# A change to a kernel

A Trainium2 kernel in Tile. Each change is traced through the code before it is run; then its result is given, and at the end why.

## The inputs

From the reference program:

~~~python
D_MODEL = 1024
BATCH = 1
SEQ = 1024
DEPTH = 2
GRID_W = 64
CTX_LEN = 256
N_MIXERS = 2
N_A = (DEPTH + N_MIXERS - 1) // N_MIXERS
N_B = DEPTH // N_MIXERS
LAST_CTX_READER = (DEPTH - 1) - ((DEPTH - 1) % N_MIXERS)
ALPHA = (2 * DEPTH) ** 0.25
BETA = (8 * DEPTH) ** -0.25
GLA_HEADS = 4
GLA_DK = D_MODEL // 2
GLA_DV = D_MODEL
GLA_DK_HEAD = GLA_DK // GLA_HEADS
GLA_DV_HEAD = GLA_DV // GLA_HEADS
GLA_RANK = 16
GLA_GATE_NORM = 16.0
GLA_CHUNK = GRID_W
GLA_Q_SCALE = GLA_DK_HEAD ** -0.5
GLA_CTX_COLS = GLA_DK + GLA_DV + 2 * GLA_RANK
GLA_IN = GLA_CTX_COLS + GLA_DK + GLA_DV
GM_WIDTH = 3 * D_MODEL
GM_GROUPS = 4
GM_CHUNK = 128
GM_ROWS_PER_CHUNK = GM_CHUNK // GRID_W
FFN_HIDDEN = -(-8 * D_MODEL // (3 * 256)) * 256
kernel_name = 'hybrid_gla_gmlp_prefix_dit'
_drawn_inputs = setup_inputs
def setup_inputs(seed: int = 0) -> dict:
    key = jax.random.key(seed)
    ks = jax.random.split(key, 24)
    D = D_MODEL
    def nrm(k, shape, s):
        return jax.random.normal(k, shape, jnp.float32) * s
    return {
        'x': nrm(ks[0], (BATCH, SEQ, D), 1.0),
        'c': nrm(ks[1], (BATCH, D), 1.0),
        'ctx': nrm(ks[2], (BATCH, CTX_LEN, D), 1.0),
        'c_ctx': nrm(ks[3], (D,), 1.0),
        'mod_w': nrm(ks[4], (DEPTH, D, 6 * D), 0.5 * D ** -0.5),
        'mod_b': nrm(ks[5], (DEPTH, 6 * D), 0.02),
        'ln_g': 1.0 + nrm(ks[6], (DEPTH, 2, D), 0.02),
        'ln_b': nrm(ks[7], (DEPTH, 2, D), 0.02),
        'gla_w_in': nrm(ks[8], (N_A, D, GLA_IN), D ** -0.5),
        'gla_w_decay': nrm(ks[9], (N_A, 2, GLA_RANK, GLA_DK), GLA_RANK ** -0.5),
        'gla_b_decay': 1.0 + nrm(ks[10], (N_A, 2, GLA_DK), 0.1),
        'gla_norm_g': 1.0 + nrm(ks[11], (N_A, GLA_DV_HEAD), 0.02),
        'gla_w_out': nrm(ks[12], (N_A, GLA_DV, D), BETA * GLA_DV ** -0.5),
        'gm_w_in': nrm(ks[13], (N_B, D, 2 * GM_WIDTH), D ** -0.5),
        'gm_ln_g': 1.0 + nrm(ks[14], (N_B, GM_WIDTH), 0.02),
        'gm_ln_b': nrm(ks[15], (N_B, GM_WIDTH), 0.02),
        'gm_w_s': nrm(ks[16], (N_B, GM_GROUPS, GM_CHUNK, GM_CHUNK), GM_CHUNK ** -0.5),
        'gm_b_s': 1.0 + nrm(ks[17], (N_B, GM_CHUNK, GM_GROUPS), 0.02),
        'gm_w_out': nrm(ks[18], (N_B, GM_WIDTH, D), BETA * GM_WIDTH ** -0.5),
        'ffn_w_gate': nrm(ks[19], (DEPTH, D, FFN_HIDDEN), D ** -0.5),
        'ffn_w_up': nrm(ks[20], (DEPTH, D, FFN_HIDDEN), D ** -0.5),
        'ffn_w_down': nrm(ks[21], (DEPTH, FFN_HIDDEN, D), BETA * FFN_HIDDEN ** -0.5),
    }
def setup_inputs(seed=0):
    import zlib
    import numpy as np
    out = dict(_drawn_inputs(seed))
    spreads = {}
    factors = {'ctx': 6.738,
     'c_ctx': 8.0,
     'mod_b': 4.215,
     'gla_w_decay': 4.64,
     'gla_b_decay': 8.0,
     'gla_norm_g': 39.487,
     'gm_ln_g': 47.88,
     'gm_ln_b': 50.073,
     'gm_b_s': 51.106}
    for name, (base, spread) in spreads.items():
        noise = np.random.default_rng([zlib.crc32(name.encode()), seed]).standard_normal(out[name].shape)
        drawn = base * np.exp(spread * noise) if base else spread * noise
        out[name] = __import__('jax').numpy.asarray(drawn.astype(out[name].dtype))
    for name, factor in factors.items():
        out[name] = (out[name] * factor).astype(out[name].dtype)
    return out
~~~

## The kernel

This version passes the check below. Parts that the changes do not touch are left out, as marked.

~~~python
import math
from contextlib import ExitStack
import concourse.bass as bass
import concourse.tile as tile
from concourse import mybir
from concourse._compat import with_exitstack
F32 = mybir.dt.float32
F32R = mybir.dt.float32r
U32 = mybir.dt.uint32
NOSYNC = mybir.DependencyInfo(mybir.DependencyClass.NoSync, mybir.DependencyReason.DATA)
AF = mybir.ActivationFunctionType
ALU = mybir.AluOpType
P = 128
D = 1024
NF = D // P
T = 1024
NT = T // P
LC = 256
NH = 4
# ... lines 20 to 24 left out
HID = 2816
NHID = HID // P
GMW = 3072
NGM = GMW // P
# ... lines 29 to 38 left out
BG = 2
EARLY = 4
BGR = 2
FBG = 2
VDEL = 2
OPEN = 1
LATE = 2
# ... lines 46 to 54 stand in the diff
def backbone(
    ctx: ExitStack,
    tc: tile.TileContext,
    x, c, ctx_in, c_ctx, mod_w, mod_b, ln_g, ln_b,
    gla_w_in, gla_w_decay, gla_b_decay, gla_norm_g, gla_w_out,
    gm_w_in, gm_ln_g, gm_ln_b, gm_w_s, gm_b_s, gm_w_out,
    ffn_w_gate, ffn_w_up, ffn_w_down,
    cst, tri, msk,
    out,
):
    nc = tc.nc
    V = nc.vector
    S = nc.scalar
    G = nc.gpsimd
# ... lines 69 to 71 left out
    rp = ctx.enter_context(tc.tile_pool(name="rp", bufs=6))
# ... lines 73 to 81 left out
    def nm(s):
        cnt[0] += 1
        return f"{s}_{cnt[0]}"
    def R(shape=(P, D), dt=F32):
        return rp.tile(list(shape), dt, tag="r", name=nm("raw"))
    def W(shape, dt=F32R):
        return wp.tile(list(shape), dt, tag="w", name=nm("w"))
    def Z(shape=(P, D), dt=F32, name="z"):
        return zp.tile(list(shape), dt, tag="z", name=nm(name))
    def SS(shape=(P, 512), dt=F32, name="s"):
        return sp.tile(list(shape), dt, tag="s", name=nm(name))
    def KK(shape=(P, P), dt=F32, name="k"):
        return kp.tile(list(shape), dt, tag="k", name=nm(name))
    def TT(n=8, name="t"):
        return tpool.tile([P, n], F32, tag="t", name=nm(name))
    def PM(shape=(P, 512)):
        return pm.tile(list(shape), F32, tag="pm", name=nm("pm"))
    def PA(shape=(P, 512)):
        return pa.tile(list(shape), F32, tag="pa", name=nm("pa"))
    def f32(ap):
        return ap.bitcast(F32)
    def sub_lo(lo, src, hi):
        V.tensor_tensor(out=lo, in0=src, in1=f32(hi), op=ALU.subtract)
    def mm3(ps, lhs, rhs, first, last):
        nc.tensor.matmul(ps, lhsT=lhs[0], rhs=rhs[0], start=first, stop=False)
        nc.tensor.matmul(ps, lhsT=lhs[0], rhs=rhs[1], start=False, stop=False)
        nc.tensor.matmul(ps, lhsT=lhs[1], rhs=rhs[0], start=False, stop=last)
    def mmf(ps, lhsT, rhs, first=True, last=True):
        nc.tensor.matmul(ps, lhsT=lhsT, rhs=rhs, start=first, stop=last)
# ... lines 111 to 120 left out
    ident = cst_t[:, 0:P]
# ... lines 122 to 125 left out
    ps = PA()
    nc.tensor.transpose(ps[:, 0:34], vec0[0:34, :], ident[0:34, 0:34])
    S.activation(cols0[:, 0:16].rearrange("p (f w) -> p f w", w=2),
                 ps[:, 0:16].rearrange("p (w f) -> p f w", w=2), AF.Silu)
# ... lines 130 to 132 left out
    def ada_acc(i, n):
        acc = Z(name="ada")
        brow = R()
        nc.sync.dma_start(brow[0:1, :], mod_b[i:i + 1, n * D:(n + 1) * D])
        for kt in range(NF):
            sc = cols0[:, 2 * kt:2 * kt + 1]
            raw = R()
            nc.sync.dma_start(raw, mod_w[i, kt * P:(kt + 1) * P, n * D:(n + 1) * D])
            if kt == 0:
                V.tensor_scalar(acc, raw, sc, None, op0=ALU.mult)
                V.tensor_tensor(out=acc[0:1, :], in0=acc[0:1, :], in1=brow[0:1, :], op=ALU.add)
            else:
                V.scalar_tensor_tensor(acc, raw, sc, acc, op0=ALU.mult, op1=ALU.add)
            if kt < NF - 1:
                yield
        return acc
    box = {}
    pending = []
    def background(steps):
        for _ in range(steps):
            if not pending:
                return
            try:
                next(pending[0])
            except StopIteration:
                pending.pop(0)
    def ada_col(acc, dst):
        ps = PA()
        for f in range(NF):
            mmf(ps[:, f:f + 1], acc[:, f * P:(f + 1) * P], ones[:, 0:1])
        V.tensor_copy(dst, ps[:, 0:NF])
    def ada_row(key, i, n):
        acc = yield from ada_acc(i, n)
        d = dr.tile([1, D], F32, name="row_" + key)
        for hh in range(2):
            sl = slice(hh * 512, (hh + 1) * 512)
            ps = PA()
            mmf(ps, ones, acc[:, sl])
            row = SS(name="grow")
            S.copy(row[0:1, :], ps[0:1, :])
            nc.sync.dma_start(d[:, sl], row[0:1, :])
        box[key] = d[0, :]
        yield
    def col_tile(name):
        return cp.tile([P, NF], F32, name=name)
    def next_cols(key, i, s, li, n_sh, n_sc):
        Sc, Bc = col_tile("S" + key), col_tile("B" + key)
        ada_col((yield from ada_acc(li, n_sh)), Bc)
        yield
        ada_col((yield from ada_acc(li, n_sc)), Sc)
        V.tensor_scalar(Sc, Sc, 1.0, None, op0=ALU.add)
        t = TT(name="lb")
        o = 48 + (i * 2 + s) * 8
        V.tensor_tensor(out=t[:, 0:NF], in0=cols1[:, o:o + 8], in1=Sc, op=ALU.mult)
        V.tensor_tensor(out=Bc, in0=Bc, in1=t[:, 0:NF], op=ALU.add)
        V.scalar_tensor_tensor(Sc, Sc, -0.5, cols1[:, 32 + o:40 + o], op0=ALU.mult, op1=ALU.mult)
        box[key] = (Sc, Bc)
# ... lines 190 to 194 left out
        for kt in range(NF):
# ... lines 196 to 207 left out
        ps = PA((P, NF, 2))
# ... lines 209 to 222 left out
    ps = PA()
# ... lines 224 to 227 left out
    def make_a(src, Sc, Bc, dst, n):
        w = n * P
        for f in range(NF):
# ... lines 231 to 235 left out
            hi, lo = dst(f)
# ... lines 237 to 246 left out
    def a_dst2(tp):
        half, o = tp // 2, (tp % 2) * 256
        return lambda f: tuple(A[half][p][f // 2][:, f % 2, o:o + 256] for p in range(2))
    def load2(src, tp):
        ts = []
# ... lines 252 to 270 left out
    def w_col(w, c0):
        raw = R((P, NF, P))
        nc.sync.dma_start(raw, w[:, c0:c0 + P].rearrange("(k p) c -> p k c", p=P))
        hi, lo = W((P, NF, P)), W((P, NF, P))
# ... lines 275 to 277 left out
    def w_blk(w, c0):
        his, los = [], []
        for g in range(2):
# ... lines 281 to 283 left out
            hi, lo = W((P, 4, 256)), W((P, 4, 256))
# ... lines 285 to 289 left out
    def w_down(w, j, grow, after=None, early=False):
        raw = Z(name="wraw") if early else R()
        load = nc.sync.dma_start(raw, w[j * P:(j + 1) * P, :])
        if early:
            queue_after(load, after)
        G.tensor_tensor(out=raw, in0=raw, in1=grow, op=ALU.mult)
        hi, lo = Z(dt=F32R, name="wd"), Z(dt=F32R, name="wd") if early else W((P, D))
# ... lines 297 to 304 left out
        for kt in range(NF):
            mm3(ps, [w[0][:, kt, :], w[1][:, kt, :]], rhs(kt), kt == 0, kt == NF - 1)
    def proj_tok(ps, wb, lhs):
        for kt in range(NF):
# ... lines 309 to 332 left out
        tc.add_manual_dep(pre.ins, after.ins.name, NOSYNC, reason="table set")
# ... lines 334 to 338 left out
    raw = R((P, NF, 32))
# ... lines 340 to 348 left out
        V.tensor_tensor(out=dst[64:96, :], in0=ps[64:96, :], in1=f32(dst[64:96, :]), op=ALU.subtract)
# ... lines 350 to 353 left out
    for half in range(2):
        ps = PM()
# ... lines 356 to 373 left out
    raw = R()
# ... lines 375 to 381 left out
    KQ = {}
    def qk_proj(c0, scale, key, half, ctile=None):
        tiles = KQ.setdefault(key, [None] * 4)
        for q in range(2):
            tiles[half * 2 + q] = Z((P, NH, 256), name=key)
        for h in range(NH):
# ... lines 388 to 390 left out
            for q in range(2):
                dst = tiles[half * 2 + q][:, h, :]
                src = ps[:, q * 256:(q + 1) * 256]
# ... lines 394 to 403 left out
        for vb in range(NH):
# ... lines 405 to 426 left out
    for _ in qk_proj(0, 1.0, "k", 1, kc):
        background(BG)
    ps = PM((P, LC))
    proj_col(ps, wa_v, ac_rhs)
    stack(ASC, ps, LC)
    for _ in v_proj(1, True):
        background(BG)
    def gates(d, stk, o):
        ps = PM()
# ... lines 436 to 438 left out
        after_set(S.activation(u, u, AF.Exp, scale=-1.0), expln)
        S.activation(u, u, AF.Ln, bias=1.0)
        V.scalar_tensor_tensor(u, ps, 0.0, u, op0=ALU.min, op1=ALU.subtract)
        g = Z((P, 2, 512), F32R, "g")
        S.copy(g[:, 0, :], u)
        G.tensor_tensor(out=g[:, 1, :], in0=u, in1=f32(g[:, 0, :]), op=ALU.subtract)
        return g
    def cums(ps, g, h, tmat):
        nc.tensor.matmul(ps, lhsT=g[:, 0, h * P:(h + 1) * P], rhs=tmat, start=True, stop=False)
        nc.tensor.matmul(ps, lhsT=g[:, 1, h * P:(h + 1) * P], rhs=tmat, start=False, stop=True)
# ... lines 449 to 459 left out
    def back_step(t):
        def put(new):
            Sb[t - 1] = new
        def load():
            vt = Z(name="vt")
            nc.sync.dma_start(vt, v_d[t * P:(t + 1) * P, :])
            return lambda h: vt[:, h * 256:(h + 1) * 256]
        return dict(d=1, stk=AS, o=t * P, old=lambda: Sb[t], put=put, v=load,
                    k=lambda h0, h1: kq("k", t, h0, h1))
    def chain(steps):
        def decay(s):
            s["g"] = gates(s["d"], s["stk"], s["o"])
        def keys(s):
            tmat, s["e0"], s["dl"] = ((TFK, 2, 1), (TBK, 0, 128))[s["d"]]
            E = s["E"] = Z((P, 4, 256), name="E")
# ... lines 475 to 490 left out
        def state(s):
            old, new, E = s["old"](), Z((P, NH, 256), name="S"), s["E"]
# ... lines 493 to 512 left out
    def rstd(ss, n, scale, eps, sqrt=False):
        v = TT(name="var")[:, 0:n]
        V.tensor_scalar(v, ss, scale, eps, op0=ALU.mult, op1=ALU.add)
# ... lines 516 to 528 left out
        V.scalar_tensor_tensor(y, w, 3.0, y, op0=ALU.subtract, op1=ALU.mult)
# ... lines 530 to 540 left out
    def stage1(n):
# ... lines 542 to 547 left out
        E = W((P, 8, P), F32)
# ... lines 549 to 554 left out
        V.tensor_tensor(out=Q[:, 1:4:2, :], in0=E[:, 1:4:2, :], in1=kh.to_broadcast([P, 2, P]), op=ALU.mult)
        V.tensor_tensor(out=Q[:, 4:6, :], in0=E[:, 4:6, :], in1=qh.to_broadcast([P, 2, P]), op=ALU.mult)
        G.tensor_tensor(out=Q[:, 6:7, :], in0=E[:, 6:7, :], in1=kh, op=ALU.mult)
        heads[n] = {"E": E, "Q": Q}
    def stage2(n):
# ... lines 560 to 564 left out
        nc.tensor.transpose(px[:, 2, :], Q[:, 3, :], ident)
        X = hd["X"] = KK(name="X")
        V.tensor_tensor(out=X, in0=px[:, 0, :], in1=diag2, op=ALU.mult)
        V.copy_predicated(X, msk_t, px[:, 1, :])
        kT = hd["kT"] = KK(name="kT")
        S.copy(kT, px[:, 2, :])
    def stage3(n):
        t, h = divmod(n, NH)
        hd, tk = heads.pop(n), tok[t]
        St.setdefault(0, S_ctx[0])
        if h == 0:
            tk["ssq"] = TT(name="ssq")
            if t < NT - 1:
                St[t + 1] = Z((P, NH, 256), name="S")
        if h % 2 == 0:
            tk["po"] = PA((P, 2, 256))
# ... lines 581 to 586 left out
        if t < NT - 1:
            pst = PA((P, 256))
            mmf(pst, hd["kT"], vh)
            V.scalar_tensor_tensor(St[t + 1][:, h, :], St[t][:, h, :], hd["E"][:, 2, P - 1:P], pst,
                                   op0=ALU.mult, op1=ALU.add)
        junk = SS((P, 256), name="junk")
        S.activation(junk, oh, AF.Square, accum_out=tk["ssq"][:, h:h + 1])
# ... lines 594 to 599 left out
    def row_tile(src, scale, after=None):
        row = Z(name="row")
        if scale == 1.0:
            queue_after(nc.sync.dma_start(row, src.partition_broadcast(P)), after)
            return row
        raw = R()
        nc.sync.dma_start(raw, src.partition_broadcast(P))
        queue_after(S.activation(row, raw, AF.Copy, scale=scale), after)
        return row
    def og_weights(fs, early=False):
        return [w_down(gla_w_out[0], f, box["g1t"], None, early) for f in fs]
    def og_lhs(fs, hl):
        for f in fs:
            hl.append([Z((P, T), F32R, "ogT") for _ in range(2)])
        for half in range(2):
            for f, h in zip(fs, hl):
                ps = PM()
                for q in range(4):
                    nc.tensor.transpose(ps[:, q * P:(q + 1) * P], OG[half * 4 + q][:, f * P:(f + 1) * P], ident)
                sl = slice(half * 512, (half + 1) * 512)
                col = norm_col[:, f % 2:f % 2 + 1]
                S.activation(h[0][:, sl], ps, AF.Copy, scale=col)
                V.scalar_tensor_tensor(h[1][:, sl], ps, col, f32(h[0][:, sl]), op0=ALU.mult, op1=ALU.subtract)
                yield
    def og_ops(fs):
        hl = []
        wds = box["wd0"] if fs[0] == 0 else og_weights(fs)
        return (lambda j, t: [hl[j][p][:, t * P:(t + 1) * P] for p in range(2)], wds, fs[0] == 0), og_lhs(fs, hl)
    og = {}
    def forward():
        stage0(0)
        for n in range(NS + 2):
            if n == NS - FR:
                box["g1t"] = row_tile(box["g1"], 1.0)
                box["wd0"] = []
            if n + FB in (NS, NS + FS):
                box["wd0"] += og_weights([len(box["wd0"])], True)
            if n == NS - 1:
                og["first"], og["steps"] = og_ops(OGB[0])
            if n >= NS + 2 - len(OGB[0]):
                next(og["steps"])
# ... lines 641 to 652 left out
            yield
    steps = ([ctx_step(1, 0), ctx_step(1, 1), ctx_step(0, 0), ctx_step(0, 1)]
             + [back_step(t) for t in range(NT - 1, 0, -1)])
    slots = chain(steps)
    fwd = forward()
    done, item = 0, 0
    for work in (qk_proj(CTX_COLS, Q_SCALE, "q", 1), qk_proj(0, 1.0, "k", 0), v_proj(0, False),
                 qk_proj(CTX_COLS, Q_SCALE, "q", 0)):
        for _ in work:
# ... lines 662 to 665 left out
            if item > 20 - LEADF:
                next(fwd)
            while done < (len(steps) + 3) * item // 20:
                next(slots, None)
# ... lines 670 to 672 left out
    for _ in fwd:
        pass
    DT0, DT1, MT = PM, PA, PA
    def down_tok(t, lhs, wds):
        res = []
        for ch in range(2):
# ... lines 679 to 682 left out
            res.append(ps)
        return res
    def add_acc(acc, pss):
        for ch in range(2):
            sl = slice(ch * 512, (ch + 1) * 512)
            V.tensor_tensor(out=acc[:, sl], in0=acc[:, sl], in1=pss[ch], op=ALU.add)
    def stats_tok(acc):
        st = kp.tile([P, 2, 6], F32, tag="st", name=nm("st"))
        for ch in range(2):
            V.bn_stats(out=st[:, ch, :], in_=acc[:, ch * 512:(ch + 1) * 512])
# ... lines 693 to 751 stand in the diff
        yield split(a22)
# ... lines 753 to 858 stand in the diff
            mean, y = stats_tok(a)
            if t in NV:
                V.tensor_scalar(a, a, mean, y, op0=ALU.subtract, op1=ALU.mult)
                return
            my = TT(name="my")[:, 0:1]
            V.scalar_tensor_tensor(my, mean, -1.0, y, op0=ALU.mult, op1=ALU.mult)
# ... lines 865 to 871 stand in the diff
    def finish_out(after):
        grow, brow = row_tile(ln_g[1, 1], -0.5, after), row_tile(ln_b[1, 1], 1.0, after)
        def norm(a, t):
            mean, y = stats_tok(a)
            cuts = 2 if t == NT - 1 else 1
            for n in range(cuts):
                w = D // cuts
                sl = slice(n * w, (n + 1) * w)
                V.scalar_tensor_tensor(a[:, sl], a[:, sl], mean, grow[:, sl], op0=ALU.subtract, op1=ALU.mult)
                V.scalar_tensor_tensor(a[:, sl], a[:, sl], y, brow[:, sl], op0=ALU.mult, op1=ALU.add)
                nc.sync.dma_start(out[0, t * P:(t + 1) * P, sl], a[:, sl])
        return norm, lambda half: iter(())
    def last_block(run, js, finish, units):
        run(js, range(4), True)
        first = finish(0)
        for n, t in enumerate(range(4, NT)):
            next(first, None)
            if n == 0:
                next(units, None)
            run(js, [t], True)
        for _ in first:
# ... lines 893 to 900 stand in the diff
        for _ in units:
            pass
    def residual(i, s, xn_d):
        def start(after):
            grow = row_tile(ln_g[i, s], -0.5 * ALPHA, after)
            for t in range(NT):
                acc[t] = Z(name="acc")
                queue_after(nc.sync.dma_start(acc[t], xn_d[t * P:(t + 1) * P, :]), after)
                V.tensor_tensor(out=acc[t], in0=acc[t], in1=grow, op=ALU.mult)
            brow = row_tile(ln_b[i, s], ALPHA, after)
            return lambda t: G.tensor_tensor(out=acc[t], in0=acc[t], in1=brow, op=ALU.add)
        return start
    def out_product(n, hidden, w_out, gate, fin, after, start, units):
        grow, wds = box.pop("opened", None) or (row_tile(box[gate], 1.0, after), {})
        hT = {}
        def prep(js):
            for j in js:
                if j not in wds:
                    wds[j] = w_down(w_out, j, grow, after=after)
                hT[j] = hidden(j, after, js is blocks[-1])
        def run(js, ts, last=False):
# ... lines 922 to 926 left out
            for t in ts:
                add_acc(acc[t], down_tok(t, lhs, [wds[j] for j in js]))
                if last:
                    norm(acc[t], t)
        sizes = SIZES[gate]
        blocks = [list(range(sum(sizes[:b]), sum(sizes[:b + 1]))) for b in range(len(sizes))]
# ... lines 933 to 941 left out
        last_block(run, blocks[-1], finish, units)
    def loaded(src):
        def hidden(j, after, apart):
            raw = R()
            nc.sync.dma_start(raw, src[j * P:(j + 1) * P, :])
            if apart:
                hs = [Z((P, 2, 512), F32R, "hT") for _ in range(2)]
                for h in range(2):
                    sl = raw[:, h * 512:(h + 1) * 512]
                    queue_after(S.copy(hs[h][:, 0], sl), after)
                    sub_lo(hs[h][:, 1], sl, hs[h][:, 0])
                return None, None, hs
            hi, lo = [Z((P, T), F32R, "hT") for _ in range(2)]
            queue_after(S.copy(hi, raw), after)
            sub_lo(lo, raw, hi)
            return hi, lo
        return hidden
    xn1 = dr.tile([T, D], F32, name="xn1")
    norm, finish = finish_next(0, 0, "SB1", xn1, box["F"])
    def og_run(ops, ts, last=False):
        lhs, wds, first = ops
        for t in ts:
            pss = down_tok(t, lhs, wds)
            if first:
                xt = R()
                nc.sync.dma_start(xt, x[0, t * P:(t + 1) * P, :])
                acc[t] = Z(name="acc")
                for ch in range(2):
                    sl = slice(ch * 512, (ch + 1) * 512)
                    V.scalar_tensor_tensor(acc[t][:, sl], xt[:, sl], ALPHA, pss[ch], op0=ALU.mult, op1=ALU.add)
            else:
                add_acc(acc[t], pss)
            if last:
# ... lines 975 to 996 stand in the diff
    h0_d = dr.tile([HID, T], F32, name="h0_d")
    h1_d = dr.tile([HID, T], F32, name="h1_d")
    xn2 = dr.tile([T, D], F32, name="xn2")
    xn3 = dr.tile([T, D], F32, name="xn3")
    for _ in og["steps"]:
        pass
    op = og["first"]
    for fs in OGB[1:]:
        nxt, steps = og_ops(fs)
        for t in range(NT):
            og_run(op, [t])
            for _ in range(2 * (t + 1) * len(fs) // NT - 2 * t * len(fs) // NT):
                next(steps)
        op = nxt
    pending += later[EARLY:]
    last_block(og_run, op, finish, ffn_units(0, h0_d, FBG))
    background(99)
    gw_in = gm_w_in[0]
    gv_d = dr.tile([T, GMW], F32, name="gv_d")
# ... lines 1016 to 1047 stand in the diff
                    if w_ == 0:
                        S.activation(vt[:, :, 0, :], q3(xs[0][n]), AF.Gelu)
                        V.tensor_tensor(out=vt[:, :, 1, :], in0=q3(r["p1"][n]), in1=q3(xs[1][n]), op=ALU.add)
                        S.activation(vt[:, :, 1, :], vt[:, :, 1, :], AF.Gelu)
                    else:
# ... lines 1053 to 1059 stand in the diff
                        gv_d[t0 * P:(t0 + 2) * P, c0 - GMW:c0 - GMW + 512].rearrange("(q p) c -> p q c", p=P),
                        vt.rearrange("p q a c -> p q (a c)"))
# ... lines 1062 to 1068 stand in the diff
    nc.sync.dma_start(bs_col, gm_b_s[0])
    per_g = NGM // GMG
    gm, vhs = {}, {}
    def v_stats():
        for t in range(NT):
            V.bn_aggr(out=mv[:, t, :], in_=gst[:, t])
        V.tensor_scalar(gr[:, 0, :], rstd(mv[:, :, 1], NT, 1.0, LN_EPS, True), -0.5, None, op0=ALU.mult)
        V.scalar_tensor_tensor(gr[:, 1, :], mv[:, :, 0], -1.0, gr[:, 0, :], op0=ALU.mult, op1=ALU.mult)
    def spatial_load(g):
        raw = gm[g] = KK(name="gw")
        nc.sync.dma_start(raw, gm_w_s[0, g])
    def spatial_turn(g):
        ps = PA((P, P))
        nc.tensor.transpose(ps, gm[g], ident)
        wT, dg = KK(name="wT"), KK(name="dg")
        V.tensor_copy(wT, ps)
        V.tensor_scalar(dg, ident, bs_col[:, g:g + 1], None, op0=ALU.mult)
        gm[g] = [wT, dg]
    def spatial_rows(g):
        wT, dg = gm[g]
        ps = PA((P, 2, P))
        mmf(ps[:, 0, :], ones, wT)
        mmf(ps[:, 1, :], ones, dg)
        rows = [KK(name="rows") for _ in range(2)]
# ... lines 1093 to 1095 left out
    def v_load(ct):
        vh = vhs[ct] = Z((P, NT, P))
        nc.sync.dma_start(vh, gv_d[:, ct * P:(ct + 1) * P].rearrange("(t p) c -> p t c", p=P))
    def v_norm(ct):
        vh = vhs[ct]
        for t in range(NT):
            S.activation(vh[:, t, :], vh[:, t, :], AF.Identity, scale=gr[:, 0, t:t + 1], bias=gr[:, 1, t:t + 1])
    def ready(u, g):
        if g is not None:
            spatial_turn(g)
        v_norm(2 * u)
        yield
        if g is not None:
            spatial_rows(g)
        v_norm(2 * u + 1)
        yield
        if u == GMW // 256 - 1:
            grow = row_tile(box["g3"], 1.0)
            box["opened"] = grow, {j: w_down(gm_w_out[0], j, grow) for j in range(OPEN)}
    def v_mix(ct, gu):
        wT, rs, rb = gm[ct // per_g]
        vh = vhs.pop(ct)
        bias = KK(name="bias")
        V.scalar_tensor_tensor(bias, rs, cols1[:, 24 + ct:25 + ct], rb,
                               op0=ALU.mult, op1=ALU.add)
        for half in range(2):
            pv = PA((P, 4, P))
            for q in range(4):
                mmf(pv[:, q, :], vh[:, half * 4 + q, :], wT)
            s = SS((P, 4, P), name="sv")
            V.scalar_tensor_tensor(s, pv, cols1[:, ct:ct + 1],
                                   bias.unsqueeze(1).to_broadcast([P, 4, P]), op0=ALU.mult, op1=ALU.add)
            sl = slice(half * 512, (half + 1) * 512)
            G.tensor_tensor(out=gu[:, sl], in0=gu[:, sl], in1=s.rearrange("p a c -> p (a c)"), op=ALU.mult)
    def v_next(u):
        if u == GMW // 256:
            return
        g = 2 * u // per_g if u == 0 else (2 * u + 2) // per_g
        g = g if g not in gm and g < GMG else None
        v_load(2 * u)
        v_load(2 * u + 1)
        if g is not None:
            spatial_load(g)
        slow.extend([VDEL, ready(u, g), 2])
# ... lines 1140 to 1160 stand in the diff
        'gm_w_out', 'ffn_w_gate', 'ffn_w_up', 'ffn_w_down']
_OUTS = [((1, T, D), 'float32')]
def _consts():
    import numpy as np
    i = np.arange(P)
    eye = np.eye(P, dtype=np.float32)
    cst = np.concatenate([eye, 1.0 + eye, np.ones((P, P), np.float32)], 1).astype(np.float32)
# ... lines 1168 to 1178 left out
def kernel(**inputs):
# ... lines 1180 to 1182 left out
    from concourse import mybir as _mybir
    from concourse.bass_utils import run_bass_kernel_spmd as _run
# ... lines 1185 to 1188 left out
    for name, a in given.items():
        a = _np.ascontiguousarray(a)
        arrays[f"in_{name}_dram"] = a
        args.append(nc.dram_tensor(f"in_{name}_dram", a.shape, _mybir.dt.from_np(a.dtype), kind="ExternalInput").ap())
    for i, (shape, dtype) in enumerate(_OUTS):
        dt = _mybir.dt.from_np(_np.dtype(dtype))
        args.append(nc.dram_tensor(f"out_{i}_dram", shape, dt, kind="ExternalOutput").ap())
# ... lines 1196 to 1199 left out
~~~

## The check

Each version is built for the chip and then run in the instruction-level simulator with its race detector on. The run must end, and the outputs must be finite and agree with the reference within bounds. A version can fail by a data race, a semaphore race, a deadlock, NaN or inf, wrong values, a read of memory that it has not written, or a refusal by the build. The simulator fills memory that was never written with NaN and refuses most reads of bytes that still belong to an earlier tile. Tile gives a tile its slot at its first write; tiles of one tag take their slots in the order in which the code first writes them, while other ready work may be reordered; a deadlock over slots is found when the kernel is built.

## Change 1, to the kernel above

~~~diff
--- before.py
+++ after.py
@@ -46,9 +46,10 @@
 LATES = (2, 0)
 LEADF = 2
 AHEAD = 17
-LEAD = 2
-GAP = 2
-DELAY = 4
+LEAD = 3
+LEADV = 2
+GAP = 1
+DELAY = 2
 OGB = [[0, 1], [2, 3], [4, 5, 6, 7]]
 SIZES = {"g2": [3] * 5 + [2, 5], "g3": [3] * 5 + [2, 2, 5], "g4": [3] * 5 + [2, 5]}
 @with_exitstack
@@ -693,59 +694,80 @@
         mv = TT(name="mv")
         V.bn_aggr(out=mv[:, 0:2], in_=st)
         return mv[:, 0:1], rstd(mv[:, 1:2], 1, 1.0, LN_EPS, True)
-    TI = {"T2": (0, 0), "T1": (0, 1), "T3": (1, 0), "T4": (1, 1)}
-    TB = [None, None]
-    def make_t(src, Sc, Bc, half):
-        b11 = [Z((P, 4, 256), F32R, "b11") for _ in range(2)]
-        b2 = [[Z((P, 2, 512), F32R, "b2") for _ in range(2)] for _ in range(2)]
-        tt = [[[Z((P, 2, 2, 256), F32R, "tt") for _ in range(2)] for _ in range(2)] for _ in range(2)]
-        TB[half] = (b11, b2, tt)
+    TB, KR = {}, {}
+    def new_op(name):
+        TB[name] = [[Z((P, 2, 512), F32R, "t" + name.lower()) for _ in range(2)] for _ in range(2)]
+    def turned(src, f):
+        ps = MT()
+        for t in range(4):
+            nc.tensor.transpose(ps[:, t * P:(t + 1) * P], src[t][:, f * P:(f + 1) * P], ident)
+        return ps
+    def make_first(src, Sc, Bc):
+        for g, name in enumerate(("B11", "B21")):
+            new_op(name)
+            KR[g] = [Z((P, 2, 512), F32, "kr") for _ in range(2)]
+            for f in range(4):
+                ff = g * 4 + f
+                S.activation(KR[g][f // 2][:, f % 2, :], turned(src, ff), AF.Identity,
+                             scale=Sc[:, ff:ff + 1], bias=Bc[:, ff:ff + 1])
+                if f % 2:
+                    hi, lo = [TB[name][p][f // 2] for p in range(2)]
+                    S.copy(hi, KR[g][f // 2])
+                    V.tensor_tensor(out=lo, in0=KR[g][f // 2], in1=f32(hi), op=ALU.subtract)
+                    yield
+    def make_second(src, Sc, Bc):
+        for name in ("T1", "T2", "T3", "B22", "T4"):
+            TB[name] = [[None] * 2 for _ in range(2)]
         for f in range(4):
             bs = []
             for g in range(2):
                 ff = g * 4 + f
-                ps = MT()
-                for t in range(4):
-                    nc.tensor.transpose(ps[:, t * P:(t + 1) * P], src[t][:, ff * P:(ff + 1) * P], ident)
                 bv = SS(name="bv")
-                S.activation(bv, ps, AF.Identity, scale=Sc[:, ff:ff + 1], bias=Bc[:, ff:ff + 1])
+                S.activation(bv, turned(src, ff), AF.Identity, scale=Sc[:, ff:ff + 1], bias=Bc[:, ff:ff + 1])
                 bs.append(bv)
             k1, k2 = bs
-            ta, tb = SS((P, 2, 256), name="ta"), SS((P, 2, 256), name="tb")
-            V.tensor_tensor(out=ta[:, 1, :], in0=k1[:, 256:512], in1=k1[:, 0:256], op=ALU.subtract)
-            V.tensor_tensor(out=tb[:, 0, :], in0=k2[:, 256:512], in1=k1[:, 256:512], op=ALU.subtract)
-            V.tensor_tensor(out=ta[:, 0, :], in0=k2[:, 256:512], in1=ta[:, 1, :], op=ALU.subtract)
-            V.tensor_tensor(out=tb[:, 1, :], in0=k2[:, 0:256], in1=ta[:, 0, :], op=ALU.subtract)
-            def split(dst, v, e):
-                S.copy(dst[0], v)
-                e.tensor_tensor(out=dst[1], in0=v, in1=f32(dst[0]), op=ALU.subtract)
-            fo = f % 2
-            split([b[:, f, :] for b in b11], k1[:, 0:256], G)
-            split([b2[p][f // 2][:, fo, :] for p in range(2)], k2, G)
-            split([tt[p][0][f // 2][:, :, fo, :] for p in range(2)], ta, V)
-            split([tt[p][1][f // 2][:, :, fo, :] for p in range(2)], tb, V)
+            o1, o2 = [KR[g][f // 2][:, f % 2, :] for g in range(2)]
+            t1, t2, t3 = [SS(name=n) for n in ("ta", "tb", "tc")]
+            sub = ALU.subtract
+            def split(name, v, e):
+                for p in range(2):
+                    if f % 2 == 0:
+                        TB[name][p][f // 2] = Z((P, 2, 512), F32R, "t" + name.lower())
+                hi, lo = [TB[name][p][f // 2][:, f % 2, :] for p in range(2)]
+                S.copy(hi, v)
+                e.tensor_tensor(out=lo, in0=v, in1=f32(hi), op=sub)
+            V.tensor_tensor(out=t1, in0=k1, in1=o1, op=sub)
+            V.tensor_tensor(out=t2, in0=k2, in1=t1, op=sub)
+            split("T2", t2, V)
+            split("T1", t1, V)
+            V.tensor_tensor(out=t3, in0=k2, in1=k1, op=sub)
+            V.tensor_tensor(out=t2, in0=o2, in1=t2, op=sub)
+            split("T3", t3, G)
+            split("B22", k2, G)
+            split("T4", t2, V)
             yield
-    def t_op(i, kt, half, p):
-        b11, b2, tt = TB[half]
-        if i == "B11":
-            return b11[p][:, kt, :]
-        if i in ("B21", "B22"):
-            o = 0 if i == "B21" else 256
-            return b2[p][kt // 2][:, kt % 2, o:o + 256]
-        m, w = TI[i]
-        return tt[p][m][kt // 2][:, w, kt % 2, :]
-    PROD = [("A11", "B11", 0), ("S2", "T2", 1), ("S1", "T1", 2), ("A12", "B21", 0),
-            ("S3", "T3", 1), ("S4", "B22", 2), ("A22", "T4", 1)]
-    def w_ops(blk, split):
-        a11, a12, a21, a22, s3 = blk
+    def t_op(i, kt, p):
+        return TB[i][p][kt // 2][:, kt % 2, :]
+    P1, P2 = ("A11", "B11", 0), ("A12", "B21", 0)
+    P3, P4 = ("S4", "B22", 2), ("A22", "T4", 1)
+    P5, P6, P7 = ("S1", "T1", 2), ("S2", "T2", 1), ("S3", "T3", 1)
+    PROD = [P1, P6, P5, P2, P7, P3, P4]
+    REST = [P6, P5, P7, P3, P4]
+    def w_ops(first, second, s3, split, lead):
+        a11, a12 = first()
         sub, add = ALU.subtract, ALU.add
         yield split(a11)
+        if lead:
+            yield split(a12)
+        a21, a22 = second()
+        s3 = s3()
         G.tensor_tensor(out=s3, in0=a11, in1=a21, op=sub)
         V.tensor_tensor(out=a21, in0=a21, in1=a22, op=add)
         V.tensor_tensor(out=a11, in0=a21, in1=a11, op=sub)
         yield split(a11)
         yield split(a21)
-        yield split(a12)
+        if not lead:
+            yield split(a12)
         G.tensor_tensor(out=a12, in0=a12, in1=a11, op=sub)
         yield split(s3)
         yield split(a12)
@@ -753,106 +775,112 @@
     slow = []
     def hp():
         return tc.high_priority(30)
-    def run_units(units):
-        ops = list(units[0][0]())
+    def step():
+        if slow:
+            slow[0] -= 1
+            if slow[0] < 0:
+                slow[0] = slow[2] - 1
+                if next(slow[1], 1) == 1:
+                    slow.clear()
+    def run_units(units, lead):
+        gens = [u[0](True) for u in units[:lead]] or [units[0][0](False)]
+        rs, xss = [{} for _ in units], [{} for _ in units]
+        def prod(n, p, op):
+            _, product, acc_of, _ = units[n]
+            xs, r = xss[n], rs[n]
+            new = p[2] not in xs
+            if new:
+                xs[p[2]] = acc_of(p[2])
+            product(xs[p[2]], op, p[1], new)
+            step()
+            def piece(k):
+                r[k] = [SS(name=k) for _ in xs[p[2]]]
+                return zip(r[k], xs[p[2]])
+            with hp():
+                if p is P1:
+                    for d, q in piece("p1"):
+                        box["p1"] = S.copy(d, q)
+                elif p is P6 or p is P7:
+                    for (d, q), b in zip(piece("u2" if p is P6 else "u3"), r["p1"]):
+                        V.tensor_tensor(out=d, in0=b, in1=q, op=ALU.add)
+                elif p is P5:
+                    for d, q in piece("e"):
+                        S.copy(d, q)
+        ops = [next(g) for g in gens]
         yield
-        for n, (_, product, accs, hs, use) in enumerate(units):
-            nxt = units[n + 1][0]() if n + 1 < len(units) else None
-            xs = accs()
-            x1, x2, x3 = xs
-            r, new, spare = {}, [], []
-            def piece(k, like):
-                if hs is None or len(hs) == 2:
-                    r[k] = [SS(name=k) for _ in like]
-                else:
-                    if not spare:
-                        t = SS(name=k)
-                        spare.extend([t[:, 256:512], t[:, 0:256]])
-                    r[k] = [spare.pop()]
-                return zip(r[k], like)
-            for m, (_, i, x) in enumerate(PROD):
-                product(xs[x], ops[m], i, m < 3)
-                if slow:
-                    slow[0] -= 1
-                    if slow[0] < 0:
-                        slow[0] = slow[2] - 1
-                        if next(slow[1], 1) == 1:
-                            slow.clear()
-                with hp():
-                    if m == 0:
-                        for d, q in piece("p1", x1):
-                            box["p0"], box["p1"] = box.get("p1"), S.copy(d, cut(q, hs))
-                    elif m == 1 or m == 4:
-                        for (d, q), p in zip(piece("u2" if m == 1 else "u3", x2), r["p1"]):
-                            V.tensor_tensor(out=d, in0=p, in1=cut(q, hs), op=ALU.add)
-                    elif m == 2:
-                        for d, q in piece("e", x3):
-                            S.copy(d, cut(q, hs))
-                if nxt is not None:
-                    new.append(next(nxt))
-            ops = new
-            use(xs, r)
+        if lead:
+            nxt = []
+            for n in range(lead):
+                prod(n, P1, ops[n])
+                nxt.append(next(gens[n]))
+            for n in range(lead):
+                prod(n, P2, nxt[n])
+            ops = []
             yield
-    def cut(t, hs):
-        if hs is None or len(hs) == 2:
-            return t
-        return t[:, hs[0] * 256:hs[0] * 256 + 256]
-    def unit_col(w, c0, hs, use):
-        def operands():
+        gen = gens[0]
+        for n, (_, _, _, use) in enumerate(units):
+            follow = None
+            if n + 1 < len(units):
+                follow = gens[n + 1] if n + 1 < lead else units[n + 1][0](False)
+            new = []
+            prods = REST if n < lead else PROD
+            while len(ops) < len(prods):
+                ops.append(next(gen))
+            for m, p in enumerate(prods):
+                prod(n, p, ops[m])
+                if follow is not None and (n + 1 >= lead or m < 5):
+                    new.append(next(follow))
+            ops, gen = new, follow
+            use(xss[n], rs[n])
+            yield
+    def unit_col(w, c0, use):
+        def operands(lead):
             raws = []
-            for g in range(2):
-                raw = R((P, 4, 256))
-                nc.sync.dma_start(
-                    raw, w[g * 512:(g + 1) * 512, c0:c0 + 256].rearrange("(k p) c -> p k c", p=P))
-                raws.append(raw)
-            s3 = SS((P, 4, P), name="s3")
-            return w_ops((raws[0][:, :, 0:P], raws[1][:, :, 0:P], raws[0][:, :, P:256], raws[1][:, :, P:256], s3),
-                         split)
+            def load():
+                for g in range(2):
+                    raw = R((P, 4, 256))
+                    nc.sync.dma_start(
+                        raw, w[g * 512:(g + 1) * 512, c0:c0 + 256].rearrange("(k p) c -> p k c", p=P))
+                    raws.append(raw)
+                return [raw[:, :, 0:P] for raw in raws]
+            return w_ops(load, lambda: [raw[:, :, P:256] for raw in raws], lambda: SS((P, 4, P), name="s3"),
+                         split, lead)
         def split(src):
             op = W((P, 2, 4, P))
             S.copy(op[:, 0], src)
             sub_lo(op[:, 1], src, op[:, 0])
             return op
         def product(ps, op, i, first):
-            for h in hs:
-                o = ps[0][:, h * 256:(h + 1) * 256]
-                for kt in range(4):
-                    for n, (a, b) in enumerate(((0, 0), (0, 1), (1, 0))):
-                        nc.tensor.matmul(o, lhsT=op[:, a, kt, :], rhs=t_op(i, kt, h, b),
-                                         start=first and h == hs[0] and kt == 0 and n == 0, stop=kt == 3 and n == 2,
-                                         skip_group_check=True)
-        return operands, product, lambda: ([PM()], [PM()], [PA()]), hs, use
-    def halves(t, hs, w):
-        return t.rearrange("p (h w t) -> p h w t", h=len(hs), w=2)[:, :, w, :]
-    def h3(t, hs):
-        return cut(t, hs).rearrange("p (h t) -> p h t", t=256)
-    def r3(t):
-        return t.rearrange("p (h t) -> p h t", t=256)
-    def act_blocks(func, ga, gb, xs, r, hs):
-        S.activation(halves(ga, hs, 0), h3(xs[0][0], hs), func)
-        V.tensor_tensor(out=halves(gb, hs, 0), in0=r3(r["p1"][0]), in1=h3(xs[1][0], hs), op=ALU.add)
-        last = G.tensor_tensor(out=halves(gb, hs, 1), in0=r3(r["u3"][0]), in1=r3(r["e"][0]), op=ALU.add)
-        V.tensor_tensor(out=halves(ga, hs, 1), in0=r3(r["u2"][0]), in1=h3(xs[2][0], hs), op=ALU.add)
-        S.activation(halves(ga, hs, 1), halves(ga, hs, 1), func)
+            for kt in range(4):
+                for n, (a, b) in enumerate(((0, 0), (0, 1), (1, 0))):
+                    nc.tensor.matmul(ps[0], lhsT=op[:, a, kt, :], rhs=t_op(i, kt, b),
+                                     start=first and kt == 0 and n == 0, stop=kt == 3 and n == 2,
+                                     skip_group_check=True)
+        return operands, product, lambda x: [(PM, PM, PA)[x]()], use
+    def half(t, w):
+        return t[:, w * 512:(w + 1) * 512]
+    def act_blocks(func, ga, gb, xs, r):
+        S.activation(half(ga, 0), xs[0][0], func)
+        V.tensor_tensor(out=half(gb, 0), in0=r["p1"][0], in1=xs[1][0], op=ALU.add)
+        last = G.tensor_tensor(out=half(gb, 1), in0=r["u3"][0], in1=r["e"][0], op=ALU.add)
+        V.tensor_tensor(out=half(ga, 1), in0=r["u2"][0], in1=xs[2][0], op=ALU.add)
+        S.activation(half(ga, 1), half(ga, 1), func)
         S.activation(gb, gb, func)
         return last
-    def mul_blocks(ga, gb, xs, r, hs):
+    def mul_blocks(ga, gb, xs, r):
         def mul(e, dst, in1):
             e.tensor_tensor(out=dst, in0=dst, in1=in1, op=ALU.mult)
-        mul(V, halves(ga, hs, 0), h3(xs[0][0], hs))
+        mul(V, half(ga, 0), xs[0][0])
         for k, x, g, w in (("p1", 1, gb, 0), ("u2", 2, ga, 1)):
             t = r[k][0]
-            V.tensor_tensor(out=t, in0=t, in1=cut(xs[x][0], hs), op=ALU.add)
-            mul(V, halves(g, hs, w), r3(t))
+            V.tensor_tensor(out=t, in0=t, in1=xs[x][0], op=ALU.add)
+            mul(V, half(g, w), t)
         t = r["u3"][0]
         G.tensor_tensor(out=t, in0=t, in1=r["e"][0], op=ALU.add)
-        mul(G, halves(gb, hs, 1), r3(t))
-    def store_rows(dst, c0, ga, gb, hs):
-        sl = slice(hs[0] * 512, (hs[-1] + 1) * 512)
-        nc.sync.dma_start(dst[c0:c0 + P, sl], ga)
-        nc.sync.dma_start(dst[c0 + P:c0 + 2 * P, sl], gb)
-    def unit_order(n):
-        return [(0, [0]), (0, [1])] + [(u, [0, 1]) for u in range(1, n)]
+        mul(G, half(gb, 1), t)
+    def store_rows(dst, c0, ga, gb):
+        nc.sync.dma_start(dst[c0:c0 + P, :], ga)
+        nc.sync.dma_start(dst[c0 + P:c0 + 2 * P, :], gb)
     acc = [None] * NT
     def finish_next(i, s, key, xn_d, after):
         def norm(a, t):
@@ -865,7 +893,7 @@
             S.activation(a, a, AF.Identity, scale=y, bias=my)
         def finish(half):
             ts = range(half * 4, half * 4 + 4)
-            yield from make_t([acc[t] for t in ts], *box[key], half)
+            yield from (make_first, make_second)[half]([acc[t] for t in ts], *box[key])
             for t in ts:
                 nc.sync.dma_start(xn_d[t * P:(t + 1) * P, :], acc[t])
         return norm, finish
@@ -893,8 +921,7 @@
             pass
         second = finish(1)
         slow.extend([DELAY, second, GAP])
-        for _ in range(box["lead"]):
-            next(units, None)
+        next(units, None)
         slow.clear()
         for _ in second:
             pass
@@ -975,22 +1002,18 @@
                 norm(acc[t], t)
     def ffn_units(i, h_d, steps):
         tiles = {}
-        def gate(u, hs):
+        def gate(u):
             def use(xs, r):
-                if len(hs) == 1:
-                    tiles[u] = [SS(name="gate"), SS(name="gate")]
-                else:
-                    tiles[u] = [Z(name="gate"), Z(name="gate")]
-                box["last"] = act_blocks(AF.Silu, *tiles[u], xs, r, hs)
-            return unit_col(ffn_w_gate[i], u * 256, hs, use)
-        def up(u, hs):
+                tiles[u] = [Z(name="gate"), Z(name="gate")]
+                box["last"] = act_blocks(AF.Silu, *tiles[u], xs, r)
+            return unit_col(ffn_w_gate[i], u * 256, use)
+        def up(u):
             def use(xs, r):
-                mul_blocks(*tiles[u], xs, r, hs)
-                store_rows(h_d, u * 256, *tiles[u], hs)
+                mul_blocks(*tiles[u], xs, r)
+                store_rows(h_d, u * 256, *tiles[u])
                 background(steps)
-            return unit_col(ffn_w_up[i], u * 256, hs, use)
-        box["lead"] = LEAD
-        return run_units([k(u, hs) for u, hs in unit_order(HID // 256) for k in (gate, up)])
+            return unit_col(ffn_w_up[i], u * 256, use)
+        return run_units([k(u) for u in range(HID // 256) for k in (gate, up)], LEAD)
     def ffn_down(i, h_d, key, ln, xn_d, fin, units):
         out_product(NHID, loaded(h_d), ffn_w_down[i], key, fin, box["last"],
                     residual(*ln, xn_d), units)
@@ -1016,32 +1039,30 @@
     gu_d = dr.tile([GMW, T], F32, name="gu_d")
     NVB = GMW // 512
     gst = cp.tile([P, NT, NVB, 6], F32, name="gst")
-    def unit_tok(w, c0, vb, hs):
+    def unit_tok(w, c0, vb):
         def load(g, o):
             raw = R((P, 4, 256))
             nc.sync.dma_start(raw, w[g * 512:(g + 1) * 512, c0 + o:c0 + o + 256].rearrange("(k p) c -> p k c", p=P))
             return raw
-        def operands():
-            return w_ops((load(0, 0), load(1, 0), load(0, 256), load(1, 256), Z((P, 4, 256), name="s3")), split)
+        def operands(lead):
+            return w_ops(lambda: [load(0, 0), load(1, 0)], lambda: [load(0, 256), load(1, 256)],
+                         lambda: Z((P, 4, 256), name="s3"), split, lead)
         def split(src):
             hi, lo = W((P, 4, 256)), W((P, 4, 256))
             S.copy(hi, src)
             sub_lo(lo, src, hi)
             return hi, lo
         def product(ps, op, i, first):
-            for hi_, h in enumerate(hs):
+            for h in range(2):
                 for q in range(2):
-                    o = ps[hi_][:, q * 256:(q + 1) * 256]
+                    o, t = ps[h][:, q * 256:(q + 1) * 256], h * 2 + q
                     for kt in range(4):
                         for n, (a, b) in enumerate(((0, 0), (0, 1), (1, 0))):
-                            nc.tensor.matmul(o, lhsT=t_op(i, kt, h, b)[:, q * P:(q + 1) * P], rhs=op[a][:, kt, :],
+                            nc.tensor.matmul(o, lhsT=t_op(i, kt, b)[:, t * P:(t + 1) * P], rhs=op[a][:, kt, :],
                                              start=first and q == 0 and kt == 0 and n == 0, stop=kt == 3 and n == 2,
                                              skip_group_check=True)
-        nh = len(hs)
-        def accs():
-            return [PM() for _ in range(nh)], [PM() for _ in range(nh)], [PA() for _ in range(nh)]
         def use(xs, r):
-            for n, h in enumerate(hs):
+            for n in range(2):
                 for w_ in range(2):
                     vt = Z((P, 2, 2, 256), name="gv")
                     q3 = lambda t: t.rearrange("p (s c) -> p s c", s=2)
@@ -1053,7 +1074,7 @@
                         V.tensor_tensor(out=vt[:, :, 0, :], in0=q3(r["u2"][n]), in1=q3(xs[2][n]), op=ALU.add)
                         G.tensor_tensor(out=vt[:, :, 1, :], in0=q3(r["u3"][n]), in1=q3(r["e"][n]), op=ALU.add)
                         S.activation(vt, vt, AF.Gelu)
-                    t0 = h * 4 + w_ * 2
+                    t0 = w_ * 4 + n * 2
                     for q in range(2):
                         V.bn_stats(out=gst[:, t0 + q, vb, :], in_=vt[:, q].rearrange("p a c -> p (a c)"))
                     nc.sync.dma_start(
@@ -1062,7 +1083,8 @@
             if vb == NVB - 1:
                 v_stats()
                 v_next(0)
-        return operands, product, accs, None, use
+        x1 = PA if vb == 0 else PM
+        return operands, product, lambda x: [(PM, x1, PA)[x]() for _ in range(2)], use
     mv = cp.tile([P, NT, 2], F32, name="gmv")
     gr = cp.tile([P, 2, NT], F32, name="grs")
     bs_col = cp.tile([P, GMG], F32, name="bs_col")
@@ -1140,21 +1162,18 @@
     def unit_u(u):
         def use(xs, r):
             ga, gb = Z(name="gu"), Z(name="gu")
-            box["last"] = act_blocks(AF.Gelu, ga, gb, xs, r, [0, 1])
+            box["last"] = act_blocks(AF.Gelu, ga, gb, xs, r)
             v_mix(2 * u, ga)
             v_mix(2 * u + 1, gb)
-            store_rows(gu_d, u * 256, ga, gb, [0, 1])
+            store_rows(gu_d, u * 256, ga, gb)
             v_next(u + 1)
-        return unit_col(gw_in, u * 256, [0, 1], use)
+        return unit_col(gw_in, u * 256, use)
     def gm_units():
-        box["lead"] = 1
-        return run_units([unit_tok(gw_in, GMW + vb * 512, vb, hs)
-                          for vb, hs in [(0, [0]), (0, [1])] + [(b, [0, 1]) for b in range(1, NVB)]]
-                         + [unit_u(u) for u in range(GMW // 256)])
+        return run_units([unit_tok(gw_in, GMW + vb * 512, vb) for vb in range(NVB)]
+                         + [unit_u(u) for u in range(GMW // 256)], LEADV)
     ffn_down(0, h0_d, "g2", (0, 0), xn1, lambda after: finish_next(0, 1, "SB2", xn2, after), gm_units())
     out_product(NGM, loaded(gu_d), gm_w_out[0], "g3", lambda after: finish_next(1, 0, "SB3", xn3, after),
                 box["p1"], residual(0, 1, xn2), ffn_units(1, h1_d, 0))
-    box["lead"] = 0
     ffn_down(1, h1_d, "g4", (1, 0), xn3, finish_out, iter(()))
 _INS = ['x', 'c', 'ctx', 'c_ctx', 'mod_w', 'mod_b', 'ln_g', 'ln_b', 'gla_w_in', 'gla_w_decay',
         'gla_b_decay', 'gla_norm_g', 'gla_w_out', 'gm_w_in', 'gm_ln_g', 'gm_ln_b', 'gm_w_s', 'gm_b_s',
~~~

### Trace

1. The hunks in order.
   - Constants: `LEAD` 2 to 3, new `LEADV = 2`, `GAP` 1, `DELAY` 2.
   - `make_t` becomes `make_first` and `make_second`, using tags "z" and "s" and PSUM through `MT` (= `PA`). `t_op` loses its `half` index.
   - `w_ops` takes loaders and a `lead` flag, which changes the order of its yields.
   - `run_units` is rewritten, with `prod`, `step`, `P1` to `P7` and `REST`.
   - `unit_col`, `act_blocks` and `mul_blocks` now work on 512-token halves, and `store_rows` stores whole rows.
   - `finish_next` picks `make_first` or `make_second`. `last_block` calls `next(units, None)` once after `slow.extend`.
   - `ffn_units` always uses "z" gate tiles. `unit_tok` gets new indices, and its x1 comes from `PA` when `vb == 0`. `gm_units` passes `LEADV`. `box["lead"]` is dropped.

2. Algebra of the token operands. `KR[0]` is B11 and `KR[1]` is B21, both from tokens 0..511. In `make_second`, k1 is B12 and k2 is B22.
   - t1 = k1 - o1 = B12 - B11 = T1, and t2 = k2 - t1 = B22 - T1 = T2.
   - t3 = k2 - k1 = T3, and the second write of t2 is o2 - T2 = T4.
   - The removed lines gave the same four: `tb[:, 1]` was B21 - T2.
   - Does the overwrite of t2 damage T2? `split("T2", t2, V)` has already emitted both reads of t2, and Tile tracks the write after them. This closes.

3. Weight operands. `load()` returns K half 0 and K half 1 of columns 0:P, which are a11 and a12. The second lambda gives columns P:256, which are a21 and a22. This is the old assignment.
   - Without lead the yields are A11, S2, S1, A12, S3, S4, A22, against `PROD = [P1, P6, P5, P2, P7, P3, P4]`. They match.
   - With lead they are A11, A12, S2, S1, S3, S4, A22, against P1, P2 and `REST = [P6, P5, P7, P3, P4]`. They match.
   - `a12 - a11` is formed after `split(a12)` in both orders, and a11 then holds S2, so S4 is right.

4. Output sums. x0 is P1 + P2, and p1 is copied between them inside `prod(n, P1, ...)`.
   - x1 gathers P6, P7, P4, with u2 = p1 + P6 and u3 = p1 + P6 + P7 taken after the matching products.
   - x2 gathers P5 and P3, with e copied after P5 and before P3 in both lists.
   - `half(ga, 1)` = u2 + x2, `half(gb, 0)` = p1 + x1, `half(gb, 1)` = u3 + e. With T4 = B21 - T2 the sign of P4 is plus. All four blocks are right.

5. Generator counts in `run_units`, with lead 3.
   - The first `next` takes A11 three times. The second runs P1 three times, takes A12 three times and runs P2 three times.
   - n=0: ops is empty, so five are drawn, and follow = gens[1] gives five. n=1: ops holds those five, so none is drawn, and follow = gens[2] gives five.
   - n=2: follow is `units[3][0](False)`, and five are drawn. n=3: `while len(ops) < len(prods)` draws two more to reach seven. A middle unit draws seven. The last has `follow = None`.
   - No generator runs past its seven yields, so no StopIteration leaks.

6. Availability of TB entries. P1 and P2 read "B11" and "B21". `for _ in first` drains `make_first` before the second `next(units)`. "T1" to "T4" and "B22" are read from REST on, after `for _ in second` has drained.
   - Each T tile gets slice `f % 2` for f = 0..3, so both slices of both tiles are written. The `KR` and B slices fill likewise.
   - Could the next layer replace TB["B11"] too early? The earlier units have all been emitted (`for _ in units`) by then, and Tile orders slot reuse.

7. `unit_tok` indices. `ps[h][:, q*256:...]` uses token tile `t = h * 2 + q` of a 512-token operand. For n=1, w_=1, `t0 = 4 + 2 = 6`, so tiles 6 and 7 go to rows 768..1023 of `gv_d`. For n=0, w_=0, t0 is 0. All eight tiles are covered once, and `gst[:, t0 + q]` follows them.

8. PSUM flags. In `unit_col` one matmul now writes 512 fp32 columns, exactly one bank. `start` is set on kt 0, n 0 of the first product into that accumulator.
   - In `unit_tok`, start is set at q 0 only. The Trainium skill's PSUM page says that the flag clears the bits of the whole bank in the written quadrants, so the first write at q 1 overwrites, and later ones add. The p1 read of a partial sum is synchronised, which the same page allows.

9. PSUM slots. The FFN lead holds three x0 in `PM`, and unit 0's x1 makes four. The old two-half `unit_tok` took two x0 and two x1 from `PM`.
   - The gm lead holds 2 + 2 x0 = 4 `PM`. Unit 0 then takes x1 from `PA` (2) and x2 from `PA` (2), four in all. For vb=1, unit 0 has released two `PM`, so x1 fits.
   - The pool depths are in left-out lines. Eight banks split four and four would hold both counts exactly, and `make_second`'s `PA` use is drained before REST.

10. Tag "r", six slots. The FFN lead loads 3 x 2 = 6 raws. Does a later raw wait on them in a cycle? The next `R()` is unit 3's, at n=2, m=0. Unit 0's raws had their last read (`split(a22)`) at n=0, and units 1 and 2 were finished through `follow`. `background` runs first in up0's `use`, after gens[2] is exhausted.
    - gm: 4 raws at lead, 6 when unit 0 calls `second()`. Unit 1's `second()` comes after unit 0's A22 split. This closes at six.

11. Tag "z". Steady state is 8 B tiles and 20 T tiles, 28, as before (2 x 14). While f=2 is written there are also two `KR` tiles and four acc, 34. In the old og block, the third step had 14 + 8 acc + 4 weights + 8 `ogT` = 34.
    - Is 34 a proven capacity? Not strictly, because other ready work may be reordered. The same freedom helps here: f=3 needs no new "z" tile and releases `KR` and acc. The count does not grow.

12. Tag "s". gm unit 0 reaches p1 4 + u2 2 + e 2 + u3 2 = 10, where an old `unit_tok` followed by a `unit_col` reached 9. Is a cycle possible with nine?
    - P3 needs only e copied, so u2 + x2 can be read into `vt` before the second u3 is written. That frees a slot independently of u3, so nine need not lock.
    - In the gm lead, p1 4 plus `bv` 2 plus t1, t2, t3 is 9.

13. Tag "w". The first `next` used to make 7 splits (14 tiles for `unit_tok`). Now it makes 3 (or 2 x 2), and each is freed by its P1. Later there are at most seven operands pending, as before.

14. Legality. GpSimd in `split("T3", t3, G)` and `split("B22", k2, G)` reads only SBUF, and u3 and e are SBUF. Vector operations have one PSUM input each (`q`, `xs[...]`). Every new half is 512 wide on both sides.

15. Names. `cut`, `h3`, `unit_order` and `box["p0"]` go, and no printed line still reads them. `box["p1"]` and `box["last"]` are still set before use, and the final `iter(())` needs no lead.

16. Weighing. No fault follows from the printed lines. The riskiest new access is the early P1 into banks held across `make_second`. It is closed by `x1 = PA if vb == 0 else PM` for gm, and by 3 + 1 `PM` for the FFN. The residual risk is a slot deadlock from pool depths that are left out. The forecast is a pass.

Verdict before the run: it passes the check (chance of passing: 82 in 100).

### Result

The version passed the check. It also gave the right result on a Trainium2 chip.

## Why change 1 passed

A near version deadlocked:

~~~text
DeadlockException: Deadlock detected!
Tile raw_2091_11856 (needed by I-11857, InstDMACopy from kernel.py::1044) is waiting for a slot of tag 'r' of pool 'rp' (bufs=6); all of that tag's slots are held by raw_1971_11164, raw_1974_11170, raw_1975_11172, raw_2081_11788, raw_2082_11790, raw_2090_11854.
If the tiles on a line above must be live at the same time, raise bufs= for their tag or give some of them another tag.
  line 1214, in kernel: with _tile.TileContext(nc) as tc:
~~~

From that version to this one:

~~~diff
--- before.py
+++ after.py
@@ -824,7 +824,8 @@
                 follow = gens[n + 1] if n + 1 < lead else units[n + 1][0](False)
             new = []
-            for m, p in enumerate(REST if n < lead else PROD):
-                while len(ops) <= m:
-                    ops.append(next(gen))
+            prods = REST if n < lead else PROD
+            while len(ops) < len(prods):
+                ops.append(next(gen))
+            for m, p in enumerate(prods):
                 prod(n, p, ops[m])
                 if follow is not None and (n + 1 >= lead or m < 5):
~~~

The weight raws of tag "r" (`bufs=6`) could most easily have broken. In the gm lead, `unit_tok` units 0 and 1 hold two each, and every `second()` loads two more. The passing version runs `while len(ops) < len(prods): ops.append(next(gen))` before any `next(follow)`. Unit 0 thus takes its two, six in all, and emits its splits through `split(a22)` before unit 1 loads its two more.

The near version drew one operand per product. After unit 0's S2 came `next(follow)`, so unit 1's `second()` asked for raws seven and eight. The message shows `raw_2091_11856`, needed by a DMA in `load`, waiting for a slot of tag 'r'. By the name counter, the holders are likely unit 0's `raw_1971`, `raw_2081`, `raw_2082` and unit 1's `raw_1974`, `raw_1975`, `raw_2090`.

The message does not print the rest of the cycle. Likely unit 0's remaining splits write "w" tiles that come after unit 1's S2 tiles in code order. Those S2 tiles need `raw_2091`, which needs a raw that unit 0's splits would free.

The deciding rule is the check's statement that tiles of one tag are first written in code order. The depth of six comes from the code and the message.

The trace in hindsight. In the first FFN, `background(steps)` in up0's `use` runs at the end of n=1, so if `pending` had work its `R()` calls would come before unit 3's at n=2, m=0. Step 10's conclusion would stand even so, since gens[2] is exhausted by then. Step 10's count for gm decided it: four raws at lead, six at unit 0's `second()`, and unit 1's `second()` only after unit 0's A22 split. That is exactly the order the near version lacked. Step 16 ranks the PSUM banks as the riskiest place, while the near run failed on "r".

Steps 9, 11, 12 and 13 lean on depths of the PSUM, "z", "s" and "w" pools that are left out. The passing build settles that their slots suffice, though not the depths themselves. The chip run gave the right result as well.

To carry over. When generators that load tiles are interleaved across units, count the live tiles of each tag at every `next`, and where the count would pass `bufs`, check that the older unit's releasing splits come in code order before the younger unit's loads.
